# A change to a kernel

A Trainium2 kernel in raw Bass. Each change is traced through the code before it is run; then its result is given, and at the end why.

## The inputs

From the reference program:

~~~python
D_MODEL = 1024
BATCH = 1
SEQ = 256
DEPTH = 1
N_HEADS = 8
HEAD_DIM = 64
ATTN_WIDTH = N_HEADS * HEAD_DIM
KV_RANK = 128
IDX_HEADS = 8
IDX_DIM = 64
TOPK_MAX = 256
Q_BLOCK = 128
CHUNK = 128
GMLP_GROUPS = 4
GMLP_GROUP_DIM = 128
GMLP_WIDTH = GMLP_GROUPS * GMLP_GROUP_DIM
NUM_BUCKETS = 32
MAX_DISTANCE = 128
N_GROUPS = 4
EXPERTS_PER_GROUP = 8
N_EXPERTS = N_GROUPS * EXPERTS_PER_GROUP
TOP_K_INNER = 2
D_FF_EXPERT = 256
EPS = 1e-6
IN_SIZES = (ATTN_WIDTH, KV_RANK, IDX_HEADS * IDX_DIM, IDX_DIM, IDX_HEADS, GMLP_WIDTH, GMLP_WIDTH, D_MODEL, D_MODEL)
IN_COLS = ATTN_WIDTH + KV_RANK + IDX_HEADS * IDX_DIM + IDX_DIM + IDX_HEADS + 2 * GMLP_WIDTH + 2 * D_MODEL
DEPTH_2 = 2
D_RG = D_MODEL
RG_HEADS = 8
RG_HEAD_DIM = D_RG // RG_HEADS
D_ML = D_MODEL
ML_HEADS = 4
ML_HEAD_DIM = D_ML // ML_HEADS
D_MIX = D_RG + D_ML
D_IN = 2 * D_RG + 3 * D_ML
CONV_WIDTH = 4
RG_C = 8.0
ML_CHUNK = 128
_drawn_inputs = setup_inputs
def setup_inputs(seed=0):
    out = dict(first_inputs(seed))
    for name, value in second_inputs(seed + 1).items():
        if name != "x":
            out[name + "_2"] = value
    return out
def setup_inputs(seed=0):
    import zlib
    import numpy as np
    out = dict(_drawn_inputs(seed))
    spreads = {}
    factors = {'kv_norm_g': 4.859,
     'ln_v_g': 8.0,
     'ln_v_b': 8.0,
     'b_spatial': 8.0,
     'norm2_g': 3.461,
     'router_group_b': 3.947,
     'router_expert_b': 3.647,
     'final_norm_g': 5.505,
     'norm_g_2': 8.0,
     'rg_conv_b_2': 6.334,
     'rg_w_a_2': 3.06,
     'rg_b_a_2': 8.0,
     'rg_b_x_2': 8.0,
     'ml_conv_b_2': 8.0,
     'ml_w_if_2': 8.0,
     'ml_norm_g_2': 8.0,
     'final_g_2': 2.854}
    for name, (base, spread) in spreads.items():
        noise = np.random.default_rng([zlib.crc32(name.encode()), seed]).standard_normal(out[name].shape)
        drawn = base * np.exp(spread * noise) if base else spread * noise
        out[name] = __import__('jax').numpy.asarray(drawn.astype(out[name].dtype))
    for name, factor in factors.items():
        out[name] = (out[name] * factor).astype(out[name].dtype)
    return out
~~~

## The kernel

This version passes the check below. Parts that the changes do not touch are left out, as marked.

~~~python
from contextlib import ExitStack
import numpy as np
import concourse.bass as bass
from concourse import mybir
F32 = mybir.dt.float32
ALU = mybir.AluOpType
ACT = mybir.ActivationFunctionType
AX = mybir.AxisListType
P = 128
T = 256
TT = T // P
D = 1024
KB = D // P
# ... lines 14 to 18 left out
EG, EPG = 4, 8
EXPERTS = EG * EPG
FF = 256
EPS = 1e-6
LAYERS = 2
MLH, MLD = 4, 256
TAPS = 4
PAD = TAPS - 1
XW = T + 4
VW = MLD + 1
CW = 256
RING = 6
SLOTS = 64
# ... lines 32 to 37 left out
V_NORM, V_ADA, V_RCW, V_MCW, V_RCB, V_BA, V_BX, V_LAM = 0, 8, 32, 64, 96, 104, 112, 120
LOG1P = [1.0 / k for k in (17, 15, 13, 11, 9, 7, 5, 3)]
class Banks:
    def __init__(self, banks, done, free):
        self.banks, self.done, self.free = banks, done, free
        self.put, self.got, self.names = 0, 0, {}
    def acquire(self, pe, name=None):
        n = self.put
        self.put += 1
        self.names[name] = n + 1
        if n >= len(self.banks):
            pe.wait_ge(self.free, n + 1 - len(self.banks))
        return self.banks[n % len(self.banks)]
# ... lines 51 to 55 left out
    def upto(self, name):
        return self.names[name]
# ... lines 58 to 66 left out
def build(nc, a, out):
    with ExitStack() as ctx:
        def sb(name, shape):
            return ctx.enter_context(nc.sbuf_tensor(name, shape, F32))
# ... lines 71 to 77 left out
        rxp = sb("rxp", [P, KB * XW])
        mxp = sb("mxp", [P, KB * XW])
        s0, s1, s2, s3, s4 = (sb(f"s{i}", [P, MLH * 2 * VW]) for i in range(5))
        z0, z1, s5, s6, s7 = (sb(n, [P, 2048]) for n in ("z0", "z1", "s5", "s6", "s7"))
        vaug_t = sb("vaug", [P, TT * MLH * VW])
        w4 = sb("w4", [P, 1024])
        gateB = sb("gateB", [P, D])
        oth_t = sb("oth", [P, 2048])
        ident = sb("ident", [P, P])
        anti = sb("anti", [P, P])
        later = sb("later", [P, P])
        ones = sb("ones", [1, P])
# ... lines 90 to 93 left out
        rowsL = sb("rowsL", [P, LAYERS, P])
        rowsM = sb("rowsM", [16, LAYERS, P])
        colL = sb("colL", [P, LAYERS, P])
        colM = sb("colM", [P, LAYERS, 16])
        small = sb("small", [P, 64])
        rt_b = sb("rt_b", [1, EG + EXPERTS])
# ... lines 100 to 106 stand in the diff
        hb = sb("hb", [P, LAYERS, 2 * KB])
        gnat = sb("gnat", [P, TT, 8])
        rsc = sb("rsc", [MLH, 4])
        cols = sb("cols", [P, 4, MLH])
        logit = sb("logit", [P, TT, EG + EXPERTS])
        comb = sb("comb", [P, TT, EXPERTS])
# ... lines 113 to 116 left out
        lneg, labs, lsp, ly, lt = (lam[:, i, :, :] for i in range(5))
        squares = s7[:, :].rearrange("p (t d) -> p t d", t=TT)
        xn = tmp[:, :].rearrange("p (t d) -> p t d", t=TT)
        qT = s0[:, 0:1024].rearrange("p (b t) -> p b t", b=4)
        qiT = s0[:, 1024:2048].rearrange("p (b t) -> p b t", b=4)
# ... lines 122 to 150 left out
        lnb = gateB[:, 512:1024]
        wsn = oth_t[:, 0:512].rearrange("p (g j) -> p g j", g=GROUPS)
        wsT = oth_t[:, 512:1024].rearrange("p (g j) -> p g j", g=GROUPS)
        bsp = rxp[0:1, 0:512]
        wi_w = mxp[:, 0:64].rearrange("p (k n) -> p k n", k=KB)
        rt_w = mxp[:, 64:64 + KB * (EG + EXPERTS)].rearrange("p (k n) -> p k n", k=KB)
# ... lines 157 to 160 left out
        hgT = z0[:, 0:KB * P].rearrange("p (b s) -> p b s", b=KB)
# ... lines 162 to 164 left out
        ye = z1[:, 0:D]
        combT = s7[:, 0:512].rearrange("p (q t) -> p q t", q=2)
        pick = mxp[:, 512:1024].rearrange("p (q t s) -> p q t s", q=2, t=TT)
# ... lines 168 to 174 stand in the diff
        gfin = gateB
        rxv = rxp[:, :].rearrange("p (b t) -> p b t", b=KB)
        mxv = mxp[:, :].rearrange("p (b t) -> p b t", b=KB)
        def v8(s):
            return s[:, 0:2048].rearrange("p (b t) -> p b t", b=KB)
        rxc, thr, thi, aa, tl = v8(s0), v8(s1), v8(s2), v8(s3), v8(s4)
        zr, zm = v8(z0), v8(z1)
        mc, mqT, mkT = v8(s5), v8(s6), v8(s7)
# ... lines 183 to 190 stand in the diff
        inter = tmp[:, 1032:1032 + 2 * VW].rearrange("p (b c) -> p b c", b=2)
        vaug = vaug_t[:, :].rearrange("p (t h c) -> p t h c", t=TT, h=MLH)
# ... lines 193 to 196 left out
        ymT = v8(s4)
# ... lines 198 to 202 left out
        A = Banks(psum[0:4], sem("a_done"), sem("a_free"))
# ... lines 204 to 207 left out
        S = {n: sem(n) for n in (
            "x_loaded", "rows_loaded", "small_loaded", "attn_loaded", "rel_loaded", "const_ready", "rowsL_loaded",
            "ssq_ready", "root_wanted", "root_ready", "xn_ready", "relrow_ready", "relrow_stored", "bias_loaded",
            "relu_used", "idx_ready", "idx_masked", "sel_ready", "mask_ready", "sc_ready", "p_ready",
            "prob_ready", "cT_wanted", "ws_masked", "vln_ready", "mg_ready", "cbc_ready", "csil_ready", "gate_b_loaded",
# ... lines 213 to 220 stand in the diff
        def cols_of(w, c, n=CW):
            return w[:, c:c + n].rearrange("(k p) c -> p k c", p=P)
        w_in = a["w_in"][0]
        chunks = []
        def add(*parts):
            chunks.append(parts)
        full = lambda t: t[:, :].rearrange("p (k c) -> p k c", k=KB)
        def colpart(lo, n):
# ... lines 229 to 254 stand in the diff
            addt((colpart(0, 128), a["rg_w_a_2"][l].rearrange("h d e -> d h e")),
                 (colpart(128, 128), a["rg_w_x_2"][l].rearrange("h d e -> d h e")))
            for c in (D, 2 * D):
                for j in range(4):
                    addt((full, cols_of(wi2, c + j * CW)))
            for n in ("ml_w_q_2", "ml_w_k_2", "ml_w_v_2"):
                addt((full, a[n][l].rearrange("h (k p) e -> p (h k) e", p=P)))
            for c in (3 * D, 4 * D):
                for j in range(4):
                    addt((full, cols_of(wi2, c + j * CW)))
            for j in range(4):
                for kh in range(2):
                    addt((full, cols_of(a["w_out_2"][l][kh * D:(kh + 1) * D, :], j * CW)))
        E0 = NB1
        L0 = NB1 + 3 * EXPERTS
        block = ctx.enter_context(nc.Block())
        nparts = [len(c) for c in chunks] + [1] * (3 * EXPERTS) + [len(c) for c in tail]
# ... lines 272 to 274 left out
            fill_value.append(filled[n % RING])
# ... lines 276 to 282 stand in the diff
                pe.wait_ge(slot_full[n % RING], fill_value[n])
                return ring[n % RING]
            def tr(dst, src, k=P):
                return pe.transpose(dst, src, ident[0:k, 0:k])
            def transpose_x(ready, tag):
                pe.wait_ge(S["xn_ready"], ready)
                for kb in range(KB):
                    b = B.acquire(pe, f"hT{tag}{kb}")
# ... lines 291 to 293 left out
            def projT(w, m, rhs, pool, name=None, nk=KB, k0=0):
                b = pool.acquire(pe, name)
                for kb in range(nk):
                    mm = pe.matmul(b[:, 0:T], w[:, (k0 + kb) * CW + m * P:(k0 + kb) * CW + (m + 1) * P], rhs[:, kb, :],
# ... lines 298 to 300 left out
            def used(pool=A, mm=None):
                if mm is None:
                    chunk_free.append((pool.done, pool.put))
                else:
# ... lines 305 to 310 stand in the diff
            tr(b[:, 0:25], rowsA[0:25, :], 25).then_inc(B.done, 1)
            pe.wait_ge(S["rel_loaded"], 32)
            b = B.acquire(pe, "relrow")
            pe.matmul(b[0:HEADS, :], relw, reltab, start=True, stop=True).then_inc(B.done, 1)
            pe.wait_ge(S["rowsL_loaded"], 16 * 20)
            for l in range(LAYERS):
                b = B.acquire(pe, f"colL{l}")
# ... lines 318 to 321 left out
            w = chunk()
            wv = full(w)
            for tt in range(TT):
                b = A.acquire(pe, f"ckv{tt}")
# ... lines 326 to 330 left out
            used()
            pe.wait_ge(S["small_loaded"], 16 * 5)
            b = A.acquire(pe, "wi")
# ... lines 334 to 338 left out
            for name in ("q", "qi"):
                for j in range(2):
                    w = chunk()
# ... lines 342 to 347 stand in the diff
                for h in range(HEADS):
                    o = (h % 2) * 64
                    b = A.acquire(pe, f"idx{tt}{h}")
                    pe.matmul(b[:, 0:ns], qiT[o:o + 64, h // 2, tt * P:(tt + 1) * P], kiT[o:o + 64, 0:ns],
                              start=True, stop=True).then_inc(A.done, 1)
            pe.wait_ge(S["ckv_ready"], 1)
            b = B.acquire(pe, "cT")
# ... lines 355 to 359 left out
            for m in range(4):
                b = A.acquire(pe, f"K{m}")
                pe.matmul(b[:, 0:T], wuk[:, m * P:(m + 1) * P], cT, start=True, stop=True).then_inc(A.done, 1)
            for tt in range(TT):
                b = A.acquire(pe, f"V{tt}")
                pe.matmul(b[:, :], cT[:, tt * P:(tt + 1) * P], wuv, start=True, stop=True).then_inc(A.done, 1)
            for j in range(2):
                w = chunk()
# ... lines 368 to 373 stand in the diff
                    b = A.acquire(pe, f"v{j}{tt}")
                    for kb in range(KB):
                        mm = pe.matmul(b[:, 0:CW], hT[:, kb, tt * P:(tt + 1) * P], w[:, kb, :],
# ... lines 377 to 382 stand in the diff
                mm = tr(b[:, g * P:(g + 1) * P], wsn[:, g, :])
# ... lines 384 to 386 left out
            def gate_job():
                if not gate_jobs:
                    return
                j, m = gate_jobs.pop(0)
                if m == 0:
                    gst["w"] = chunk()
# ... lines 393 to 398 stand in the diff
                    o = (h % 2) * 64
                    for tt in range(TT):
                        ns = (tt + 1) * P
                        b = B.acquire(pe, f"S{h}{tt}")
# ... lines 403 to 405 left out
                        pe.matmul(b[:, 0:ns], qT[o:o + 64, h // 2, tt * P:(tt + 1) * P], kvT[o:o + 64, h // 2, 0:ns],
                                  start=False, stop=True).then_inc(B.done, 1)
                gate_job()
                if h >= 1:
# ... lines 410 to 412 left out
                    b = A.acquire(pe, f"pT{g}")
# ... lines 414 to 427 left out
            pe.wait_ge(S["ln_loaded"], 48)
# ... lines 429 to 445 left out
            for j in range(4):
                w = full(chunk())
                for tt in range(TT):
                    b = B.acquire(pe, f"xo{j}{tt}")
                    for kb in range(KB):
                        mm = pe.matmul(b[:, 0:CW], mgT[:, kb, tt * P:(tt + 1) * P], w[:, kb, :],
                                       start=(kb == 0), stop=(kb == KB - 1))
                    mm.then_inc(B.done, 1)
                used(B)
            transpose_x(2, "B")
            pe.wait_ge(B.free, B.upto("hTB7"))
            b = B.acquire(pe, "router")
            NR = EG + EXPERTS
            for tt in range(TT):
                for kb in range(KB):
                    pe.matmul(b[:, tt * NR:(tt + 1) * NR], hT[:, kb, tt * P:(tt + 1) * P], rt_w[:, kb, :],
# ... lines 462 to 475 stand in the diff
            fullest = pe.value_load(most[0:1, 0:1], min_val=0, max_val=T)
            assert RING == 6
# ... lines 478 to 483 left out
            def gather(p, q, first=False):
                pe.wait_ge(S["slots_ready"], p * 8 + 8)
                for hf in range(2):
                    for kb in range(4):
                        for tt in range(TT):
                            c = (4 * hf + kb) * P
                            mm = pe.matmul(psum[hf][:, kb * P:(kb + 1) * P], xg[:, tt, c:c + P], pick[:, q, tt, :],
# ... lines 491 to 580 left out
            state["n"] = L0
            for p in range(PAIRS):
                for done, n in ((S["gate_done"], 1), (S["gu_done"], 1), (S["down_done"], 4)):
                    chunk_free.extend([(done, n * (2 * p + 1)), (done, n * (2 * p + 2))])
# ... lines 585 to 613 stand in the diff
                    w = chunk()
                    for m in range(2):
                        projT(w, m, hT, A, f"rx{l}{2 * j + m}")
                    used()
                w = full(chunk())
                for h in range(KB):
                    pe.wait_ge(S["conv_ready"], l * KB + h + 1)
                    b = A.acquire(pe, f"ri{l}{h}")
                    pe.matmul(b[:, 0:T], w[:, h, 0:P], rxc[:, h, :], start=True, stop=True)
                    pe.matmul(b[:, T:2 * T], w[:, h, P:2 * P], rxc[:, h, :], start=True, stop=True).then_inc(A.done, 1)
                used()
                for name in ("rz", "mx"):
                    for j in range(4):
                        w = chunk()
                        for m in range(2):
                            projT(w, m, hT, A, f"{name}{l}{2 * j + m}")
                        used()
# ... lines 631 to 666 left out
                pe.wait_ge(S["gate_b_loaded"], 16 * 3 * LAYERS)
# ... lines 668 to 694 left out
                pe.wait_ge(S["row_ready"], 3 * (l + 1))
# ... lines 696 to 699 left out
                for c in range(TT):
                    for h in range(MLH):
# ... lines 702 to 704 left out
                        pe.matmul(b[:, 0:P], ident[:, :], later[:, :], start=False, stop=True).then_inc(A.done, 1)
# ... lines 706 to 720 left out
                    if c == 0:
                        pe.wait_ge(S["kw_ready"], MLH * (l + 1))
# ... lines 723 to 729 left out
                pe.wait_ge(S["hq_ready"], l + 1)
# ... lines 731 to 752 left out
        def _(sp):
            sp.dma_start(x[:, 0, :], a["x"][0, 0:P, :]).then_inc(S["x_loaded"], 16)
            sp.dma_start(x[:, 1, :], a["x"][0, P:T, :]).then_inc(S["x_loaded"], 16)
            def load(n, parts):
                if n >= RING:
                    sp.wait_ge(*chunk_free[n - RING])
                for dst, src in parts:
                    sp.dma_start(dst(ring[n % RING]), src).then_inc(slot_full[n % RING], 16)
# ... lines 761 to 770 left out
            with sp.Fori(1, PAIRS) as i:
                for k, (kind, used_sem, per_expert) in enumerate(kinds):
                    for par in range(2):
                        n0 = E0 + 2 * k + par
                        sp.wait_ge(used_sem, i * (2 * per_expert) + (par - 1) * per_expert)
                        dst, src = expert_part(i * 2 + par, kind)
                        sp.dma_start(dst(ring[n0 % RING]), src).then_inc(slot_full[n0 % RING], 16)
            for n, parts in enumerate(tail):
                load(L0 + n, parts)
            for tt in range(TT):
                sp.wait_ge(S["layer_done"], LAYERS + tt + 1)
# ... lines 782 to 784 left out
        def _(act):
# ... lines 786 to 792 left out
                    step(f(squares[:, tt, :], x[:, tt, :], ACT.Square, accum_out=small[:, tt:tt + 1]), S["ssq_ready"])
# ... lines 794 to 799 stand in the diff
            act.wait_ge(B.free, B.upto("colA"))
            step(f(csil[:, :], colA[:, 17:25], ACT.Tanh, scale=0.5), S["csil_tanh"])
# ... lines 802 to 805 left out
            out_copy(kiT, T)
# ... lines 807 to 816 stand in the diff
                    k = tt * HEADS + h
# ... lines 818 to 821 left out
            for m in range(4):
                out_copy(kvT[:, m, :], T)
            for tt in range(TT):
# ... lines 825 to 833 stand in the diff
            def gate_job():
# ... lines 835 to 840 stand in the diff
                    for tt in range(TT):
# ... lines 842 to 846 left out
                        step(f(prob[h % 2][tt][:, 0:ns], sc[:, tt, 0:ns], ACT.Exp, bias=rt[:, tt:tt + 1],
# ... lines 848 to 857 left out
            sumsq()
# ... lines 859 to 864 stand in the diff
                    if k == 0:
# ... lines 866 to 871 stand in the diff
                for hf in range(2):
                    act.wait_ge(S["gather_done"], p * 2 + (hf + 1))
                    f(hgT[:, 4 * hf:4 * hf + 4, :], psum[hf][:, :].rearrange("p (b s) -> p b s", b=4), ACT.Copy) \
# ... lines 875 to 877 left out
            def pair(p, q):
                act.wait_ge(S["gu_done"], p * 2 + 2)
                f(thgs, psum[3][:, 0:FF], ACT.Tanh, scale=0.5).then_inc(S["tanh_gate"], 1)
# ... lines 881 to 884 left out
                for hf in range(2):
                    if hf == 0:
# ... lines 887 to 889 left out
                    f(ye[:, hf * 512:(hf + 1) * 512], psum[5 + hf][:, :], ACT.Copy).then_inc(S["ye_ready"], 1)
            def gate_tanh(e, par):
# ... lines 892 to 896 left out
                f(thg[:, par, :], psum[par][:, :], ACT.Tanh, scale=0.5).then_inc(S["tanh_gate"], 1)
            with act.If(fullest < SLOTS + 1):
# ... lines 899 to 906 left out
            with act.Else():
                gate_tanh(0, 0)
                gate_tanh(1, 1)
                with act.Fori(1, EXPERTS // 2) as i:
                    for j in range(2):
                        gate_tanh(i * 2 + j, j)
# ... lines 913 to 930 stand in the diff
                    b = A.take(act)
                    if h == 0:
                        act.wait_ge(S["mod_ready"], l + 1)
                    step(f(thr[:, h, :], b[:, 0:T], ACT.Tanh, scale=0.5, bias=hb[:, l, h:h + 1]))
                    step(f(thi[:, h, :], b[:, T:2 * T], ACT.Tanh, scale=0.5, bias=hb[:, l, KB + h:KB + h + 1]), A.free)
                for h in range(KB):
                    step(f(aa[:, h, :], thr[:, h, :], ACT.Exp, scale=n4[:, 1, h:h + 1], bias=n4[:, 1, h:h + 1]))
                    step(f(tl[:, h, :], thr[:, h, :], ACT.Tanh, scale=n4[:, 0, h:h + 1], bias=n4[:, 0, h:h + 1]),
                         S["rg_gate"])
                def silu_part(dst, th_dst, name):
                    for m in range(KB):
                        b = A.take(act)
                        step(f(dst[:, m, :], b[:, 0:T], ACT.Copy))
                        step(f(th_dst[:, m, :], b[:, 0:T], ACT.Tanh, scale=0.5), A.free)
# ... lines 945 to 954 left out
                for h in range(MLH):
                    b = A.take(act)
                    step(f(mqT[:, 2 * h:2 * h + 2, :], b[:, :].rearrange("p (m t) -> p m t", m=2), ACT.Copy,
                           scale=0.5), A.free)
                for h in range(MLH):
                    b = A.take(act)
                    step(f(mkT[:, 2 * h:2 * h + 2, :], b[:, :].rearrange("p (m t) -> p m t", m=2), ACT.Copy,
                           scale=0.5), A.free)
                for hp in range(2):
                    b = A.take(act)
                    step(f(knat[:, 2 * hp:2 * hp + 2, :], b[:, :].rearrange("p (h c) -> p h c", h=2), ACT.Copy,
                           scale=0.5 * MLD ** -0.5), A.free)
# ... lines 967 to 984 left out
                act.wait_ge(S["row_wanted"], l + 1)
# ... lines 986 to 989 left out
                for c in range(TT):
                    for h in range(MLH):
# ... lines 992 to 998 left out
                        if c == 1:
                            b = A.take(act)
                            act.wait_ge(B.free, B.upto(f"cols{l}"))
                            if h >= 2:
                                act.wait_ge(S["hh_ready"], k8 - 1)
# ... lines 1004 to 1008 left out
                for c in range(TT):
                    for h in range(MLH):
                        act.wait_ge(S["hh_ready"], l * 8 + c * MLH + h + 1)
# ... lines 1012 to 1014 left out
            act.wait_ge(S["layer_done"], LAYERS)
# ... lines 1016 to 1018 left out
        def _(v):
            step = Chain(v, s_dve)
            tsc, stt, tten = v.tensor_scalar, v.scalar_tensor_tensor, v.tensor_tensor
# ... lines 1022 to 1031 left out
            def take_hT(scale, shift=None):
                for kb in range(KB):
                    b = B.take(v)
                    if shift is None:
                        step(tsc(hT[:, kb, :], b[:, 0:T], scale[:, kb:kb + 1], None, ALU.mult), B.free)
                    else:
                        step(tsc(hT[:, kb, :], b[:, 0:T], scale[:, kb:kb + 1], shift[:, kb:kb + 1], ALU.mult, ALU.add),
                             B.free)
            def log1p(dst, e, y, t):
                step(tsc(t, e, 2.0, None, ALU.add))
                step(v.reciprocal(t, t))
                step(tten(y, e, t, ALU.mult))
                step(tten(t, y, y, ALU.mult))
                step(tsc(dst, t, LOG1P[0], None, ALU.mult))
                for c in LOG1P[1:]:
                    step(stt(dst, dst, c, t, ALU.add, ALU.mult))
                step(stt(dst, dst, 1.0, y, ALU.add, ALU.mult))
                step(tsc(dst, dst, 2.0, None, ALU.mult))
# ... lines 1050 to 1057 left out
            for l in range(LAYERS):
                b = B.take(v)
                step(v.tensor_copy(colL[:, l, :], b[:, 0:P]))
                step(v.tensor_copy(colM[:, l, :], b[:, P:P + 16]), B.free)
# ... lines 1062 to 1068 stand in the diff
                ins = tsc(ckv[:, tt, :], ckv[:, tt, :], small[:, 6 + tt:7 + tt], None, ALU.mult)
                step(ins, S["ckv_ready"]) if tt == 1 else step(ins)
            v.wait_ge(A.free, A.upto("wi"))
            for tt in range(TT):
                ns = (tt + 1) * P
                for h in range(HEADS):
# ... lines 1075 to 1079 left out
                    else:
                        step(stt(idx[:, tt, 0:ns], r, wi[:, tt, h:h + 1], idx[:, tt, 0:ns], ALU.mult, ALU.add),
# ... lines 1082 to 1084 left out
            for tt in range(TT):
                ns = (tt + 1) * P
                v.wait_ge(S["idx_masked"], tt + 1)
                for r in range(TOPK // 8):
                    step(v.max(m8[:, :], idx[:, tt, 0:ns]))
# ... lines 1090 to 1095 stand in the diff
                step(v.bn_aggr(vst[:, 8 + 2 * tt:10 + 2 * tt], vst[:, 0:6]))
                step(v.tensor_copy(small[:, 12 + tt:13 + tt], vst[:, 9 + 2 * tt:10 + 2 * tt]))
            rstd(small[:, 12:14], small[:, 12:14], 1.0)
            v.wait_ge(S["ln_loaded"], 48)
            for tt in range(TT):
                step(tsc(gv[:, tt, :], gv[:, tt, :], vst[:, 8 + 2 * tt:9 + 2 * tt], small[:, 12 + tt:13 + tt],
                         ALU.subtract, ALU.mult))
                step(tten(gv[:, tt, :], gv[:, tt, :], lng, ALU.mult))
                ins = tten(gv[:, tt, :], gv[:, tt, :], lnb, ALU.add)
# ... lines 1105 to 1200 left out
            def act_own(p):
                v.wait_ge(S["tanh_gate"], p + 1)
                stt(sg[:, 0:FF], thgs, 1.0, psum[3][:, 0:FF], ALU.add, ALU.mult).then_inc(S["silu_ready"], 1)
                v.wait_ge(S["silu_ready"], p + 1)
                tten(he, psum[3][:, FF:2 * FF], sg[:, 0:FF], ALU.mult).then_inc(S["he_ready"], 1)
                v.wait_ge(S["he_ready"], p + 1)
            def mix_add(p):
                for r in range(4):
# ... lines 1209 to 1212 left out
                    tten(xs, psum[(7, 4)[r % 2]][:, :], xs, ALU.add).then_inc(S["down_out"], 2)
# ... lines 1214 to 1258 left out
            v.wait_ge(S["down_out"], 4 * EXPERTS)
            norm_x()
            v.wait_ge(S["gfin_loaded"], 16)
            for tt in range(TT):
                ins = stt(x[:, tt, :], x[:, tt, :], small[:, 2 + tt:3 + tt], gfin[:, :], ALU.mult, ALU.mult)
                if tt == 1:
# ... lines 1265 to 1288 stand in the diff
                        ins = stt(dst[:, m, :], src[:, m, j:j + T], wcol(j, m), dst[:, m, :], ALU.mult, ALU.add)
                        step(ins, signal) if j == TAPS - 1 else step(ins)
                if l == 0:
                    v.wait_ge(S["pads_ready"], 1)
                for m in range(KB):
                    v.wait_ge(A.free, A.upto(f"rx{l}{m}"))
                    conv(rxc, rxv, lambda j, m: colL[:, l, V_RCW + j * KB + m:V_RCW + j * KB + m + 1],
                         lambda m: colL[:, l, V_RCB + m:V_RCB + m + 1], m, S["conv_ready"])
                v.wait_ge(S["rg_gate"], KB * (l + 1))
                step(tten(thr[:, :, :], aa[:, :, :], aa[:, :, :], ALU.mult))
                step(stt(tl[:, :, :], thr[:, :, :], 1.0, tl[:, :, :], ALU.add, ALU.mult), S["rg_root_wanted"])
                step(stt(thi[:, :, :], thi[:, :, :], 1.0, rxc[:, :, :], ALU.add, ALU.mult))
                v.wait_ge(A.free, A.upto(f"rz{l}7"))
                step(stt(zr[:, :, :], mth[:, :, :], 1.0, zr[:, :, :], ALU.add, ALU.mult), S["z_used"])
                for m in range(KB):
                    v.wait_ge(A.free, A.upto(f"mx{l}{m}"))
                    conv(mc, mxv, lambda j, m: colL[:, l, V_MCW + j * KB + m:V_MCW + j * KB + m + 1],
# ... lines 1306 to 1314 left out
                v.wait_ge(S["gate_b_loaded"], 16 * 3 * LAYERS)
# ... lines 1316 to 1375 left out
                for j in range(4):
                    for tt in range(TT):
# ... lines 1378 to 1380 left out
                        ins = tten(xs, xs, hn[:, 0:CW], ALU.add)
                        step(ins, S["layer_done"]) if (j, tt) == (3, 1) else step(ins)
            norm_x()
            v.wait_ge(S["gfin_loaded"], 32)
            for tt in range(TT):
                step(stt(xn[:, tt, :], x[:, tt, :], small[:, 2 + tt:3 + tt], gfin[:, :], ALU.mult, ALU.mult),
                     S["layer_done"])
        @block.gpsimd
        def _(g):
            step = Chain(g, s_pool)
            step(g.memset(ident[:, :], 0.0))
            step(g.affine_select(out=ident[:, :], in_=ident[:, :], compare_op=ALU.not_equal, fill=1.0, base=0,
# ... lines 1393 to 1396 left out
            step(g.memset(later[:, :], 0.0))
# ... lines 1398 to 1404 stand in the diff
            step(g.memset(onesr[:, :], 1.0))
# ... lines 1406 to 1410 left out
            def vec(dst, name, src, s):
                g.dma_start(dst, src).then_inc(s, 16)
# ... lines 1413 to 1431 left out
            g.dma_start(norm2, bcast(a["norm2_g"][0], D)).then_inc(S["norm2_loaded"], 16)
            s = S["small_loaded"]
            NR = EG + EXPERTS
            g.dma_start(wi_w[:, :, :], cols_of(w_in, C_WI, 8)).then_inc(s, 16)
            g.dma_start(rt_w[:, :, 0:EG], cols_of(a["router_group_w"][0], 0, EG)).then_inc(s, 16)
            g.dma_start(rt_w[:, :, EG:NR], cols_of(a["router_expert_w"][0], 0, EXPERTS)).then_inc(s, 16)
# ... lines 1438 to 1442 left out
            g.dma_start(lng, bcast(a["ln_v_g"][0], 512)) \
                .then_inc(S["ln_loaded"], 16)
            g.dma_start(lnb, bcast(a["ln_v_b"][0], 512)).then_inc(S["ln_loaded"], 16)
            g.dma_start(bsp[0:1, :], a["b_spatial"].rearrange("a g i -> a (g i)")).then_inc(S["ln_loaded"], 16)
# ... lines 1447 to 1463 left out
            for l in range(LAYERS):
# ... lines 1465 to 1468 left out
                        .then_inc(S["gate_b_loaded"], 16)
            g.wait_ge(S["vln_ready"], 1)
            g.dma_start(gfin[:, :], bcast(a["final_norm_g"], D)).then_inc(S["gfin_loaded"], 16)
            g.wait_ge(S["rstd_used"], 1)
# ... lines 1473 to 1482 stand in the diff
    n = np.maximum(T - 1 - np.arange(512), 0)
# ... lines 1484 to 1489 left out
def kernel(**inputs):
# ... lines 1491 to 1498 left out
    out = nc.dram_tensor("out", (1, T, D), F32, kind="ExternalOutput").ap()
# ... lines 1500 to 1502 left out
~~~

## The check

Each version is built for the chip and then run in the instruction-level simulator with its race detector on. The run must end, and the outputs must be finite and agree with the reference within bounds. A version can fail by a data race, a semaphore race, a deadlock, NaN or inf, wrong values, a read of memory that it has not written, or a refusal by the build. The simulator fills memory that was never written with NaN and refuses most reads of bytes that still belong to an earlier tile. The race detector takes semaphore waits and drains, with what follows from them, as order. Queue order serves between TensorE's matmuls and transposes, except in the row-tile case below; on another engine it does not order a compute instruction's write after an earlier compute instruction's read, whatever the distance. It also counts as data races, when nothing orders them, two engines on one PSUM bank and 32-partition quadrant, reads included; two matmuls from different row tiles of one tiling mode into one bank and quadrant; and two Pool instructions in which different Q7 cores both read or both write the same 16 partitions, the cores being counted from each operand's start partition. A wait on an engine's compute instruction covers its earlier compute instructions. Most reads of SBUF or PSUM bytes last written under another tensor's name are refused, padding included.

## Change 1, to the kernel above

~~~diff
--- before.py
+++ after.py
@@ -100,7 +100,8 @@
         wif = sb("wif", [P, LAYERS, 24, 8])
         bif = sb("bif", [MLH, LAYERS, 2])
         csil = sb("csil", [P, KB])
-        modc = sb("modc", [P, 16])
+        adac = sb("adac", [P, LAYERS, 3 * KB])
+        allone = sb("allone", [P, P])
         gs = sb("gs", [P, KB])
         n4 = sb("n4", [P, 2, KB])
         lam = sb("lam", [P, 5, LAYERS, KB])
@@ -168,7 +169,9 @@
         pickw = mxp[:, 1024:1536].rearrange("p (q t s) -> p q t s", q=2, t=TT)
         slotno = mxp[:, 1536:1536 + SLOTS]
         upto = rxp[:, 512:512 + P]
-        allone = rxp[:, 640:640 + P]
+        csil32 = rxp[:, 896:896 + KB * 32].rearrange("p (k n) -> p k n", k=KB)
+        quarters = rxp[:, 1152:1152 + CW]
+        every32 = rxp[:, 1408:1409]
         key = rxp[:, 768:768 + TT * EXPERTS].rearrange("p (t e) -> p t e", t=TT)
         member = rxp[:, 832:832 + TT * EXPERTS].rearrange("p (t e) -> p t e", t=TT)
         norm2 = oth_t[:, 1024:2048]
@@ -183,8 +186,7 @@
         mth = v8(tmp)
         mvT = v8(s3)
         rows = s2[0:MLH, 0:8 * T].rearrange("p (r t) -> p r t", r=8)
-        adab = z1[0:1, 0:D]
-        cBC = v8(z0)[:, :, 0:P]
+        gdiag = z0[:, 0:KB * P].rearrange("p (k n) -> p k n", k=KB)
         ebuf = tmp[:, 256:512].rearrange("p (b t) -> p b t", b=2)
         stb = tmp[:, 512:768].rearrange("p (b t) -> p b t", b=2)
         hn = tmp[:, 768:768 + VW]
@@ -213,8 +215,8 @@
             "exp_wanted", "exp_ready", "comb_ready", "tanh_gate", "silu_ready", "he_ready", "gu_done",
             "gate_done", "down_done", "down_out", "gfin_loaded", "x_stored", "mod_ready", "conv_ready", "rg_gate", "rg_root_wanted",
             "rg_root", "mconv_ready", "mtanh_ready", "mc_ready", "pads_ready", "lf_wanted", "lf_ready",
-            "row_wanted", "row_ready", "kw_ready", "hh_ready", "hq_ready", "y_ready",
-            "adab_loaded", "layer_done", "sp_wanted", "sp_ready", "csil_wanted", "csil_tanh", "hT_ready", "ln_loaded",
+            "row_wanted", "row_ready", "kw_ready", "hh_ready", "hq_ready",
+            "layer_done", "sp_wanted", "sp_ready", "csil_wanted", "csil_tanh", "hT_ready", "ln_loaded",
             "norm2_loaded", "routed", "most_ready", "slots_ready", "gather_done", "gather_ready", "combT_done",
             "combT_ready", "ye_ready", "mixed", "heT_done", "heT_ready", "down_half",
             "z_used", "rg_done", "oth_ready", "ckv_ready", "rstd_used", "hb_ready")}
@@ -229,26 +231,32 @@
             return lambda t: full(t)[:, :, lo:lo + n]
         add((colpart(0, 128), cols_of(w_in, C_CKV, 128)), (colpart(128, 64), cols_of(w_in, C_KI, 64)),
             (colpart(192, 64), cols_of(w_in, C_KI, 64)))
+        ada_left = [(l, j) for l in range(LAYERS) for j in range(3 * D // CW)]
+        def add_ada(n=1):
+            for _ in range(n):
+                l, j = ada_left.pop(0)
+                add((full, cols_of(a["w_ada_2"][l], j * CW)))
         for c in (C_Q, C_QI, C_U, C_V):
             for j in range(2):
                 add((full, cols_of(w_in, c + j * CW)))
+                add_ada()
         for c in (C_GA, C_GB):
             for j in range(4):
                 add((full, cols_of(w_in, c + j * CW)))
+                add_ada()
         for j in range(4):
             add((lambda t: full(t)[:, 0:4, :], cols_of(a["w_proj_a"][0], j * CW)),
                 (lambda t: full(t)[:, 4:8, :], cols_of(a["w_proj_b"][0], j * CW)))
         for j in range(4):
             add((full, cols_of(a["w_out"][0], j * CW)))
+        add_ada(8)
+        assert not ada_left
         first_expert_chunk = len(chunks)
-        assert first_expert_chunk == 25
         NB1 = first_expert_chunk
         tail = []
         def addt(*parts):
             tail.append(parts)
         for l in range(LAYERS):
-            for j in range(12):
-                addt((full, cols_of(a["w_ada_2"][l], j * CW)))
             wi2 = a["w_in_2"][l]
             for j in range(4):
                 addt((full, cols_of(wi2, j * CW)))
@@ -276,7 +284,7 @@
         chunk_free = []
         @block.tensor
         def _(pe):
-            state = {"n": 0, "free": 0}
+            state = {"n": 0, "free": 0, "ada": 0}
             def chunk(k=None):
                 n = state["n"]
                 state["n"] += 1
@@ -305,6 +313,31 @@
                     state["free"] += 1
                     mm.then_inc(chunk_used, 1)
                     chunk_free.append((chunk_used, state["free"]))
+            def ada_columns():
+                n = state["ada"] - 1
+                pe.wait_ge(A.free, A.upto(f"ada{n}"))
+                b = A.acquire(pe, f"adac{n}")
+                for m in range(2):
+                    mm = pe.matmul(b[:, m:m + 1], quarters[:, m * P:(m + 1) * P], every32, start=True, stop=True)
+                mm.then_inc(A.done, 1)
+            def ada_job():
+                n = state["ada"]
+                state["ada"] += 1
+                if n:
+                    state["ada"] = n
+                    ada_columns()
+                    state["ada"] = n + 1
+                else:
+                    pe.wait_ge(S["csil_ready"], 1)
+                w = full(chunk())
+                b = A.acquire(pe, f"ada{n}")
+                for k in range(2):
+                    for quarter in range(4):
+                        kb = 2 * quarter + k
+                        mm = pe.matmul(b[32 * quarter:32 * (quarter + 1), 0:CW], csil32[:, kb, :], w[:, kb, :],
+                                       start=(k == 0), stop=(k == 1))
+                mm.then_inc(A.done, 1)
+                used()
             pe.wait_ge(S["const_ready"], 1)
             pe.wait_ge(S["rows_loaded"], 16 * 5)
             b = B.acquire(pe, "colA")
@@ -342,6 +375,7 @@
                     for m in range(2):
                         projT(w, m, hT, A, f"{name}{2 * j + m}")
                     used()
+                    ada_job()
             pe.wait_ge(A.free, A.upto("qi3"))
             for tt in range(TT):
                 ns = (tt + 1) * P
@@ -368,6 +402,7 @@
                 for m in range(2):
                     projT(w, m, hT, A, f"u{2 * j + m}")
                 used()
+                ada_job()
             for j in range(2):
                 w = full(chunk())
                 for tt in range(TT):
@@ -377,6 +412,7 @@
                                        start=(kb == 0), stop=(kb == KB - 1))
                     mm.then_inc(A.done, 1)
                 used()
+                ada_job()
             pe.wait_ge(S["ws_masked"], 1)
             b = A.acquire(pe, "wsT")
             for g in range(GROUPS):
@@ -393,6 +429,7 @@
                 projT(gst["w"], m, hT, A, f"g{2 * j + m}")
                 if m == 1:
                     used()
+                    ada_job()
             for h in range(HEADS + 1):
                 gate_job()
                 if h < HEADS:
@@ -462,14 +499,17 @@
                               start=(kb == 0), stop=False)
                 mm = pe.matmul(b[:, tt * NR:(tt + 1) * NR], ones[0:1, :], rt_b[0:1, :], start=False, stop=True)
             mm.then_inc(B.done, 1)
+            for _ in range(8):
+                ada_job()
+            ada_columns()
             pe.wait_ge(S["routed"], TT)
             b = B.acquire(pe, "rank")
             pe.matmul(b[:, 0:EXPERTS], upto, member[:, 0, :], start=True, stop=True)
             pe.matmul(b[:, EXPERTS:2 * EXPERTS], upto, member[:, 1, :], start=True, stop=False)
-            pe.matmul(b[:, EXPERTS:2 * EXPERTS], allone, member[:, 0, :], start=False, stop=True)
-            for tt in range(TT):
-                pe.matmul(b[:, 2 * EXPERTS:3 * EXPERTS], allone, member[:, tt, :], start=(tt == 0), stop=(tt == 1))
-            pe.matmul(b[:, 3 * EXPERTS:3 * EXPERTS + SLOTS], allone, upto[:, 0:SLOTS], start=True, stop=True) \
+            pe.matmul(b[:, EXPERTS:2 * EXPERTS], allone[:, :], member[:, 0, :], start=False, stop=True)
+            for tt in range(TT):
+                pe.matmul(b[:, 2 * EXPERTS:3 * EXPERTS], allone[:, :], member[:, tt, :], start=(tt == 0), stop=(tt == 1))
+            pe.matmul(b[:, 3 * EXPERTS:3 * EXPERTS + SLOTS], allone[:, :], upto[:, 0:SLOTS], start=True, stop=True) \
                 .then_inc(B.done, 1)
             pe.wait_ge(A.free, A.put)
             pe.wait_ge(S["most_ready"], 1)
@@ -585,29 +625,11 @@
             assert len(chunk_free) == L0
             pe.wait_ge(S["down_out"], 4 * EXPERTS)
             for l in range(LAYERS):
-                pe.wait_ge(S["csil_ready"], 1)
-                b = A.acquire(pe, f"mod{l}")
-                for j in range(8):
-                    w = chunk()
-                    for m in range(2):
-                        c = 2 * j + m
-                        for kb in range(KB):
-                            mm = pe.matmul(b[:, c:c + 1], w[:, kb * CW + m * P:kb * CW + (m + 1) * P],
-                                           csil[:, kb:kb + 1], start=(kb == 0), stop=(kb == KB - 1))
-                    if j < 7:
-                        used(mm=mm)
-                mm.then_inc(A.done, 1)
-                used()
                 pe.wait_ge(S["cbc_ready"], l + 1)
-                pe.wait_ge(S["adab_loaded"], 16 * (l + 1))
-                for j in range(4):
-                    w = full(chunk())
-                    b = A.acquire(pe, f"gate{l}{j}")
-                    for kb in range(KB):
-                        pe.matmul(b[:, 0:CW], cBC[:, kb, :], w[:, kb, :], start=(kb == 0), stop=False)
-                    pe.matmul(b[:, 0:CW], ones[0:1, :], adab[0:1, j * CW:(j + 1) * CW], start=False,
-                              stop=True).then_inc(A.done, 1)
-                    used()
+                for hf in range(2):
+                    b = A.acquire(pe, f"gate{l}{hf}")
+                    pe.matmul(b[:, :], allone[:, :], gdiag[:, 4 * hf:4 * hf + 4, :], start=True, stop=True) \
+                        .then_inc(A.done, 1)
                 transpose_x(3 + l, f"L{l}")
                 pe.wait_ge(B.free, B.upto(f"hTL{l}7"))
                 for j in range(4):
@@ -794,6 +816,15 @@
             def out_copy(dst, n, func=ACT.Copy, **k):
                 b = A.take(act)
                 step(f(dst, b[:, 0:n], func, **k), A.free)
+            ada = {"n": 0}
+            def ada_columns():
+                l, j = divmod(ada["n"] - 1, 3 * D // CW)
+                out_copy(adac[:, l, 2 * j:2 * j + 2], 2)
+            def ada_job():
+                if ada["n"]:
+                    ada_columns()
+                ada["n"] += 1
+                out_copy(quarters, CW)
             act.wait_ge(S["x_loaded"], 32)
             sumsq()
             roots(1, small[:, 2:4])
@@ -807,10 +838,13 @@
             b = A.take(act)
             step(f(wi, b[:, 0:16].rearrange("p (t h) -> p t h", t=TT), ACT.Copy, scale=IDX_SCALE), A.free)
             roots(2, small[:, 6:8])
-            for m in range(4):
-                out_copy(qT[:, m, :], T)
-            for m in range(4):
-                out_copy(qiT[:, m, :], T)
+            act.wait_ge(S["sp_wanted"], 1)
+            step(f(labs, labs, ACT.Exp, scale=-1.0), S["sp_ready"])
+            for dst in (qT, qiT):
+                for m in range(4):
+                    out_copy(dst[:, m, :], T)
+                    if m % 2:
+                        ada_job()
             for tt in range(TT):
                 ns = (tt + 1) * P
                 for h in range(HEADS):
@@ -825,9 +859,12 @@
                 out_copy(vnat[:, tt, :], 512)
             for m in range(4):
                 out_copy(guT[:, m, :], T, ACT.Gelu_apprx_tanh)
+                if m % 2:
+                    ada_job()
             for j in range(2):
                 for tt in range(TT):
                     out_copy(gv[:, tt, j * CW:(j + 1) * CW], CW, ACT.Gelu_apprx_tanh)
+                ada_job()
             out_copy(wsT, 512)
             roots(3, small[:, 12:14])
             gates = [(tga, m) for m in range(KB)] + [(tgb, m) for m in range(KB)]
@@ -835,6 +872,8 @@
                 if gates:
                     t, m = gates.pop(0)
                     out_copy(t[:, m, :], T, ACT.Tanh, scale=0.5)
+                    if m % 2:
+                        ada_job()
             for h in range(HEADS + 1):
                 gate_job()
                 if h < HEADS:
@@ -859,6 +898,8 @@
             roots(4, small[:, 2:4])
             for tt in range(TT):
                 for k in range(2):
+                    ada_job()
+                    ada_job()
                     act.wait_ge(S["exp_wanted"], 2 * tt + k + 1)
                     n = (EG, EPG)[k]
                     src = rt[:, 8:12] if k == 0 else rt[:, 16:24]
@@ -866,6 +907,7 @@
                         step(f(rt[:, 12:16], src, ACT.Exp, accum_out=rt[:, 7:8]), S["exp_ready"])
                     else:
                         step(f(rt[:, 24:32], src, ACT.Exp), S["exp_ready"])
+            ada_columns()
             act.wait_ge(S["most_ready"], 1)
             fullest = act.value_load(most[0:1, 0:1], min_val=0, max_val=T)
             def gathered(p, q):
@@ -913,18 +955,15 @@
             act.wait_ge(S["down_out"], 4 * EXPERTS)
             sumsq()
             roots(5, small[:, 2:4])
-            act.wait_ge(S["sp_wanted"], 1)
-            step(f(labs, labs, ACT.Exp, scale=-1.0), S["sp_ready"])
             for l in range(LAYERS):
                 if l == 0:
                     act.wait_ge(S["rstd_used"], 1)
                 else:
                     act.wait_ge(S["layer_done"], l)
-                out_copy(modc[:, :], 16)
-                for j in range(4):
-                    out_copy(gateB[:, j * CW:(j + 1) * CW], CW)
                 sumsq()
                 roots(6 + 2 * l, small[:, 2:4])
+                for hf in range(2):
+                    out_copy(gateB[:, hf * 512:(hf + 1) * 512], 512)
                 for m in range(KB):
                     out_copy(rxv[:, m, PAD:PAD + T], T)
                 for h in range(KB):
@@ -1062,7 +1101,11 @@
             take_hT(colA[:, 0:8])
             v.wait_ge(S["csil_tanh"], 1)
             step(stt(csil[:, :], csil[:, :], 1.0, colA[:, 17:25], ALU.add, ALU.mult))
-            step(tsc(csil[:, :], csil[:, :], 0.5, None, ALU.mult), S["csil_ready"])
+            step(tsc(csil[:, :], csil[:, :], 0.5, None, ALU.mult))
+            step(v.tensor_copy(csil32, csil[:, :].unsqueeze(2).broadcast_to([P, KB, 32])), S["csil_ready"])
+            step(tsc(lneg, colL[:, :, V_LAM:V_LAM + KB], -1.0, None, ALU.mult))
+            step(tten(labs, lneg, colL[:, :, V_LAM:V_LAM + KB], ALU.max))
+            step(tsc(hb[:, :, :], colL[:, :, V_BA:V_BA + 2 * KB], 0.5, None, ALU.mult), S["sp_wanted"])
             v.wait_ge(A.free, A.upto("ckv1"))
             rstd(small[:, 6:8], small[:, 4:6], 1.0 / RANK)
             for tt in range(TT):
@@ -1090,6 +1133,9 @@
                     step(v.match_replace(idx[:, tt, 0:ns], m8[:, :], idx[:, tt, 0:ns], TAKEN))
                 step(tsc(maskb[:, tt, 0:ns], idx[:, tt, 0:ns], TAKEN, None, ALU.is_equal))
                 step(tsc(maskb[:, tt, 0:ns], maskb[:, tt, 0:ns], -1.0, BIG, ALU.add, ALU.mult), S["sel_ready"])
+            v.wait_ge(S["sp_ready"], 1)
+            log1p(lsp, labs, ly, lt)
+            step(stt(lsp, lneg, 0.0, lsp, ALU.max, ALU.add))
             v.wait_ge(A.free, A.upto("v11"))
             for tt in range(TT):
                 step(v.bn_stats(vst[:, 0:6], gv[:, tt, :]))
@@ -1265,24 +1311,21 @@
                     step(ins, S["rstd_used"])
                 else:
                     step(ins)
-            step(tsc(lneg, colL[:, :, V_LAM:V_LAM + KB], -1.0, None, ALU.mult))
-            step(tten(labs, lneg, colL[:, :, V_LAM:V_LAM + KB], ALU.max), S["sp_wanted"])
-            v.wait_ge(S["sp_ready"], 1)
-            log1p(lsp, labs, ly, lt)
-            step(stt(lsp, lneg, 0.0, lsp, ALU.max, ALU.add))
-            step(tsc(hb[:, :, :], colL[:, :, V_BA:V_BA + 2 * KB], 0.5, None, ALU.mult), S["hb_ready"])
             for l in range(LAYERS):
-                step(v.tensor_copy(cBC[:, :, :], csil[:, :].unsqueeze(2).broadcast_to([P, KB, P])), S["cbc_ready"])
+                mod = adac[:, l, :]
+                if l == 0:
+                    v.wait_ge(A.free, A.upto("adac23"))
+                step(tten(mod, mod, colL[:, l, V_ADA:V_ADA + 3 * KB], ALU.add))
+                step(tten(gdiag, ident[:, :].unsqueeze(1).broadcast_to([P, KB, P]),
+                          mod[:, 2 * KB:3 * KB].unsqueeze(2).broadcast_to([P, KB, P]), ALU.mult), S["cbc_ready"])
+                step(stt(gs[:, :], mod[:, KB:2 * KB], 1.0, colL[:, l, V_NORM:V_NORM + KB], ALU.add, ALU.mult))
+                step(tsc(n4[:, 0, :], lsp[:, l, :], 4.0, None, ALU.mult))
+                step(tsc(n4[:, 1, :], lsp[:, l, :], -4.0, None, ALU.mult), S["mod_ready"])
                 norm_x()
                 for tt in range(TT):
                     ins = tsc(xn[:, tt, :], x[:, tt, :], small[:, 2 + tt:3 + tt], None, ALU.mult)
                     step(ins, S["xn_ready"]) if tt == 1 else step(ins)
-                v.wait_ge(A.free, A.upto(f"mod{l}"))
-                step(tten(modc[:, :], modc[:, :], colL[:, l, V_ADA:V_ADA + 16], ALU.add))
-                step(stt(gs[:, :], modc[:, 8:16], 1.0, colL[:, l, V_NORM:V_NORM + KB], ALU.add, ALU.mult))
-                step(tsc(n4[:, 0, :], lsp[:, l, :], 4.0, None, ALU.mult))
-                step(tsc(n4[:, 1, :], lsp[:, l, :], -4.0, None, ALU.mult), S["mod_ready"])
-                take_hT(gs, modc)
+                take_hT(gs, mod)
                 def conv(dst, src, wcol, bcol, m, signal):
                     step(tsc(dst[:, m, :], src[:, m, 0:T], wcol(0, m), bcol(m), ALU.mult, ALU.add))
                     for j in range(1, TAPS):
@@ -1398,7 +1441,10 @@
             step(g.affine_select(out=later[:, :], in_=later[:, :], compare_op=ALU.is_ge, fill=-BIG, base=0,
                                  pattern=[[1, P]], channel_multiplier=-1))
             step(g.memset(ones[:, :], 1.0))
-            step(g.memset(allone, 1.0))
+            step(g.memset(allone[:, :], 1.0))
+            step(g.memset(every32, 0.0))
+            for quarter in range(4):
+                step(g.memset(rxp[32 * quarter:32 * quarter + 1, 1408:1409], 1.0))
             step(g.memset(upto, 1.0))
             step(g.affine_select(out=upto, in_=upto, compare_op=ALU.is_ge, fill=0.0, base=0, pattern=[[1, P]],
                                  channel_multiplier=-1))
@@ -1473,10 +1519,6 @@
             step(g.memset(rxp[:, :], 0.0))
             step(g.memset(mxp[:, :], 0.0))
             step(g.memset(vaug_t[:, :], 1.0), S["pads_ready"])
-            for l in range(LAYERS):
-                if l:
-                    g.wait_ge(S["layer_done"], l)
-                g.dma_start(adab[0:1, :], a["b_ada_2"][l:l + 1, 2 * D:3 * D]).then_inc(S["adab_loaded"], 16)
             g.wait_ge(S["layer_done"], LAYERS)
             g.dma_start(gfin[:, :], bcast(a["final_g_2"], D)).then_inc(S["gfin_loaded"], 16)
 def bucket_of_distance():
~~~

### Trace

1. Inventory, in diff order.
- Allocations: `modc` goes; `adac` [128,2,24] and `allone` [128,128] come.
- Views: `csil32` = rxp 896:1152, `quarters` = rxp 1152:1408, `every32` = rxp column 1408. `adab` and `cBC` give way to `gdiag` = z0 0:1024.
- Semaphores: `y_ready` and `adab_loaded` go.
- Chunks: 24 ada chunks move from the tail into the first list; the assert on 25 goes.
- PE: `ada_columns` and `ada_job` (A banks) are placed in the q/qi, u, v, gate and router parts. `allone[:, :]` feeds "rank". The layer's mod and gate blocks become two `gdiag` matmuls.
- ACT: matching `ada_job` calls, the Exp of `labs` moved early, gateB copies moved after `roots`.
- DVE: `csil32`, `lneg`, `labs`, `hb` early; log1p after selection; a new layer head.
- Pool: memsets of `allone` and `every32`; the `adab` DMAs after the pad memsets go.

2. Chunk order. The list holds 1 + 8·2 + 8·2 + 4 + 4 + 8 = 49 chunks, and 24 = 2·12 ada pieces are consumed. PE takes q0, ada0, q1, ada1, and so on. In gates it takes one chunk at m = 0 and one ada after m = 1, then 4 proj, 4 out and 8 ada. The orders match. Does the expert loop care about 25? 49 % 6 = 1 = 25 % 6, so every expert keeps its ring slot. The tail starts at 145, also residue 1. Lines 272 to 274, which compute the fill values, are left out.

3. Order in pool A. First trip: PE makes q0, q1, ada0; ACT copies two q blocks, then `quarters`. Second: PE makes q2, q3, adac0, ada1; ACT copies q2, q3, then adac columns 0:2, then `quarters`. Last: after eight router jobs PE calls `ada_columns` with n = 23, and ACT's last call has `ada["n"] - 1` = 23, giving l = 1, j = 11, columns 22:24. The pools stay in step.

4. Could ACT overwrite `quarters` while PE still reads it? ACT takes adac{n-1} from `A.done` before ada{n}, and that completion is the PE read. In the other direction PE waits `A.free` up to ada{n-1}. Both directions are ordered.

5. Column tiles. Each ada matmul has K = 128 and M = 32 and writes partitions 32·quarter onwards. The Trainium skill's PSUM page states that `first_mm` clears one bank on the written quadrants only, so the four interleaved groups do not disturb each other. All share one row tile. kb = 2·quarter + k covers 0..7 once. The 32 rows of a quarter are equal, and `every32` has ones at 0, 32, 64, 96, so the product adds the four partial sums. The two adac matmuls with start=True write different columns, and the data survives the clear.

6. Operands of the new head. `gdiag[p,k,n]` = ident[p,n]·mod[p,16+k], and an all-ones matmul gives gate[k·128+n] on all partitions. 512 fp32 columns fill one bank. `ident` reached PE through `const_ready` and DVE through `B.done`. V_ADA 8 to 32 has room for 24 columns; the row loads are left out.

7. Is there a deadlock over the early softplus? DVE signals `sp_wanted` before it enters `rstd` for `ckv`. ACT serves `roots(2)` and then waits `sp_wanted`. DVE waits `sp_ready` only after selection. No cycle forms. `hb` is covered for ACT by `mod_ready`. No printed line waits on `hb_ready`, whose increment is gone.

8. WAR on `n4` at l = 1: DVE rewrites it after having waited `rg_gate` at 8 in layer 0, whose last increment follows ACT's last read of `n4`. That is ordered.

9. Waits that went with removed blocks. The old PE ran `pe.wait_ge(S["adab_loaded"], 16 * (l + 1))`. Pool issued that DMA after
`step(g.memset(rxp[:, :], 0.0))`, `step(g.memset(mxp[:, :], 0.0))` and the `vaug_t` memset with `pads_ready`. The load's wait therefore also placed the `rxp` clear before the old gate matmuls, and by `A.done` before ACT's later copies into `rxv`. Does another line keep that order now?

10. Follow l = 0. DVE signals `rstd_used`. Pool waits it, then clears all 2080 columns of `rxp`. ACT also waits only `rstd_used`, runs `sumsq()`, `roots(6)`, two gateB copies, and then `out_copy(rxv[:, m, PAD:PAD + T], T)`, which writes `rxp` columns 3:259 for m = 0 on all partitions. Both engines start from the same signal.

11. Candidate edges from the clear to ACT's copy. PE's path is `down_out`, `cbc_ready`, the gate matmuls, `xn_ready` in `transpose_x`, `B.free`, chunk and `projT`. `cbc_ready` comes from DVE's `gdiag` step; `xn_ready` follows `norm_x` on DVE. DVE's pads wait, `v.wait_ge(S["pads_ready"], 1)`, stands after `take_hT`, inside the conv section, so it orders DVE's convolution and what follows from it, not ACT's first rx copies. ACT's printed head has no `pads_ready`, and the tail's ring loads depend on PE consumption, not on Pool.

12. Does time close it? ACT's copy probably comes microseconds later, since norm, transposes and projections stand between. The Trainium skill's architecture page describes engines as independent streams synchronized only through semaphores, so distance gives no order. Two writers of the same `rxp` bytes remain unordered, and the detector counts that.

13. Is the mx half exposed too? ACT copies mx after the ri banks, which PE makes after `conv_ready`, which DVE signals after `pads_ready`. That half is closed; only the rx copies are open. The memset against earlier `quarters` and `csil32` readers is ordered through the expert phase and `rstd_used`.

14. Space grows by 192 + 512 − 64 = 640 bytes per partition; the total cannot be formed from the printed allocations.

15. Weighing. The ada path, chunk order and pools close. Certain on every schedule is the missing edge between Pool's `rxp` clear and ACT's first rx copies, lost with the `adab` loads. Values would likely still agree, so the race detector should report first. Unseen lines (`hb_ready` waits, row loads) carry a smaller risk. The forecast is a data race on `rxp`.

Verdict before the run: it fails with a data race (chance of passing: 7 in 100).

### Result

The version failed with a data race.

~~~text
RaceCondition: Single-core race (core 0)
WRITE(rxp) without proper synchronization with prior op WRITE(rxp) which is Pool instruction #85, but this WRITE is only synchronized with Pool instructions through #77.
Prior Instruction I-7931 :  PL Memset wait:S[rstd_used]>=1 out=[dt.float32@rxp_set:[[2080, 128], [1, 2080]]] mode=Const constant=0  update:S[pool_step]++1
Current Instruction I-4696 : ACT Activation wait:S[a_done]>=126 out=[dt.float32@rxp_set+3:[[2080, 128], [1, 256]]] in=[dt.float32@bank1_set:[[512, 128], [1, 256]], 0, 1, 0] func=ActivationFunctionType.Copy  update:S[a_free]++1
~~~

## Trying a fix

Steps 9 to 12 found this fault. The prior write, Pool #85, is the `rxp` clear behind `rstd_used`; the current one is ACT's first copy into `rxv`, columns 3 to 258, behind `a_done` at 126. ACT is ordered with Pool only through #77, so it needs `pads_ready`.

~~~diff
--- before.py
+++ after.py
@@ -965,4 +965,6 @@
                 for hf in range(2):
                     out_copy(gateB[:, hf * 512:(hf + 1) * 512], 512)
+                if l == 0:
+                    act.wait_ge(S["pads_ready"], 1)
                 for m in range(KB):
                     out_copy(rxv[:, m, PAD:PAD + T], T)
~~~

`pads_ready` rides on the `vaug_t` memset, which follows both clears, so one wait orders every later ACT write into `rxv` and `mxv`. Pool needs only `rstd_used` to reach it, which DVE signals before its layer head, so no cycle forms. No space and no increment is added. What remains is a fault that this race hid: a left-out line on `hb_ready`, or an order that the moved `gateB` copies or the early `n4` write lost. The printed lines show none. Chance of passing: 84 in 100.

The patched version passed the check.

The run confirms that the wait on `pads_ready` closes the race and that no second fault shows; the patched version was not run on a chip. It cures the fault: ACT's layer-0 copies now follow the clears. They also wait for the `vaug_t` memset, which they do not need. PE could wait before its rx projections instead. "Pool needs only `rstd_used`" is false: `g.wait_ge(S["vln_ready"], 1)` stands earlier in its stream.

## Why change 1 failed

The rule is that two engines' writes to the same bytes need a semaphore path between them, however far apart they stand. The Trainium skill's architecture page agrees that engines are ordered only by semaphores.

Before the change that path ran from Pool's `adab` load through PE's wait on `adab_loaded` and the gate matmuls to ACT. That each Pool `step` waits for its predecessor is likely; `Chain` is left out.

A late clear would erase projections on a chip too, though the long path before the copy makes that unlikely (not run).

The trace in hindsight. The forecast was right, for the right cause. Steps 9 to 11 decided it.

One loose claim is step 10's "ACT also waits only `rstd_used`". The gateB and rx copies also wait on `a_done`; step 11 follows that path and finds no Pool edge there.

The recounts hold: 49 first-list chunks, tail at 145, 24 ada pieces, 640 bytes.

The pass of the patched version settles, for the checker, the unseen fill values, row loads and `hb_ready` waits left open in steps 2, 6 and 15. Step 13's finding that the mx copies were already ordered fits the printed waits. No second fault was named.

To carry over. When a change deletes a DMA together with the wait on it, list what the issuing engine did before that DMA: here the wait also ordered a whole-buffer memset before another engine's writes to the same bytes, and the remaining semaphore was waited on only by a third engine, later.
